# A change to a kernel

A Trainium2 kernel in raw Bass. Each change is traced through the code before it is run; then its result is given, and at the end why.

## The inputs

From the reference program:

~~~python
D_MODEL = 2048
BATCH = 1
SEQ = 256
DEPTH = 2
MIX_WIDTH = D_MODEL
N_MIXERS = 4
GROUP_WIDTH = MIX_WIDTH // N_MIXERS
FN_HEADS = 4
FN_HEAD_DIM = GROUP_WIDTH // FN_HEADS
S5_GROUP_CH = 16
S5_GROUPS = GROUP_WIDTH // S5_GROUP_CH
S5_STATE = 64
HEAD_DIM = 128
ATT_HEADS = GROUP_WIDTH // HEAD_DIM
KV_HEADS = ATT_HEADS // 2
Q_BLOCK = 128
GRID_W = 64
ROPE_THETA = 10000.0
AXIS_ROT_DIM = HEAD_DIM // 2
RW_HEAD_DIM = 64
RW_HEADS = GROUP_WIDTH // RW_HEAD_DIM
RW_DECAY_LORA = 32
RW_AICL_LORA = 32
RW_GATE_LORA = 96
RW_GN_EPS = 64e-5
PEER_HEADS = 8
PEER_KEY_DIM = 128
PEER_HALF = PEER_KEY_DIM // 2
PEER_N_KEYS = 128
PEER_EXPERTS = PEER_N_KEYS * PEER_N_KEYS
PEER_TOPK = 16
PEER_CHUNK = 128
NORM_EPS = 1e-6
COL_SIZES = (GROUP_WIDTH, GROUP_WIDTH, ATT_HEADS * HEAD_DIM, KV_HEADS * HEAD_DIM,
             KV_HEADS * HEAD_DIM, GROUP_WIDTH, GROUP_WIDTH, GROUP_WIDTH, GROUP_WIDTH)
PROJ_WIDTH = sum(COL_SIZES)
kernel_name = 'hymba_style_hybrid_encoder_peer'
~~~

The reference program's inputs, by name, type and shape:

~~~text
x: float32 [1, 256, 2048]
norm_mix: float32 [2, 2048]
w_in: float32 [2, 2048, 4096]
fourier_w: float32 [2, 512, 512]
s5_lam_re: float32 [2, 2, 32, 64]
s5_lam_im: float32 [2, 2, 32, 64]
s5_log_step: float32 [2, 2, 32]
s5_b_re: float32 [2, 2, 32, 64, 16]
s5_b_im: float32 [2, 2, 32, 64, 16]
s5_c_re: float32 [2, 2, 32, 16, 64]
s5_c_im: float32 [2, 2, 32, 16, 64]
s5_d: float32 [2, 32, 16]
s5_w_glu: float32 [2, 512, 512]
attn_q_norm: float32 [2, 128]
attn_k_norm: float32 [2, 128]
rwkv_mu: float32 [2, 4, 2, 512]
rwkv_w0: float32 [2, 2, 512]
rwkv_w1: float32 [2, 2, 512, 32]
rwkv_w2: float32 [2, 2, 32, 512]
rwkv_a0: float32 [2, 2, 512]
rwkv_a1: float32 [2, 2, 512, 32]
rwkv_a2: float32 [2, 2, 32, 512]
rwkv_g1: float32 [2, 512, 96]
rwkv_g2: float32 [2, 96, 512]
rwkv_k_k: float32 [2, 512]
rwkv_k_a: float32 [2, 512]
rwkv_r_k: float32 [2, 8, 64]
rwkv_ln_w: float32 [2, 512]
rwkv_ln_b: float32 [2, 512]
branch_norm: float32 [2, 2048]
w_out: float32 [2, 2048, 2048]
norm_ffn: float32 [2, 2048]
peer_w_query: float32 [2, 2048, 1024]
peer_sub_keys: float32 [2, 8, 2, 128, 64]
peer_u: float32 [2, 16384, 2048]
peer_v: float32 [2, 16384, 2048]
~~~

## The kernel

This version passes the check below. Parts that the changes do not touch are left out, as marked.

~~~python
import math
from contextlib import ExitStack
import numpy as np
import concourse.bass as bass
from concourse import mybir
P = 128
F32 = mybir.dt.float32
U32 = mybir.dt.uint32
ALU = mybir.AluOpType
ACT = mybir.ActivationFunctionType
AX = mybir.AxisListType
DEPTH, SEQ, D = 2, 256, 2048
TB = SEQ // P
KT = D // P
GW = 512
GT = GW // P
# ... lines 17 to 19 left out
HEAD = 128
SCALE = HEAD ** -0.5
S5P, S5C, S5G = 64, 16, 32
CH = 32
NCH = SEQ // CH
# ... lines 25 to 40 stand in the diff
                  ("r_k", 4), ("ln_w", 4), ("ln_b", 4), ("branch", 16), ("s5_d", 4), ("q_norm", 1), ("k_norm", 1)):
    ROWS[_name] = (sum(n for _, n in ROWS.values()), _n)
NROWS = sum(n for _, n in ROWS.values())
assert NROWS <= P
MIX_TABLES = ("rot", "cos", "sin", "dft_ch", "dft_seq")
def constants(mixing):
    p = np.arange(P)[:, None]
    q = np.arange(P)[None, :]
    parts = {"ident": p == q, "ones": np.ones((P, P)), "heads": p // RH == q // RH}
# ... lines 50 to 54 left out
    parts["cos"] = np.tile(np.cos(ang).T, (2, 1))
    parts["sin"] = np.tile(np.sin(ang).T, (2, 1))
# ... lines 57 to 60 left out
    parts["dft_seq"] = np.concatenate([np.cos(sq), -np.sin(sq)], 2).reshape(P, TB * 2 * SEQ)
    s16, s32 = p // 16 == q // 16, p // CH == q // CH
    parts["m16U"], parts["m16L"] = s16 & (q > p), s16 & (q < p)
    parts["mXU"], parts["mXL"] = s32 & ~s16 & (q > p), s32 & ~s16 & (q < p)
    parts["m32U"], parts["m32L"] = s32 & (q > p), s32 & (q < p)
# ... lines 66 to 71 stand in the diff
    parts["eps_kk"] = np.full((P, 1), 1e-12)
    parts["eps_gn"] = np.full((P, 1), 64e-5)
    parts = {k: v for k, v in parts.items() if (k in MIX_TABLES) == mixing}
    where, at = {}, 0
    for k, v in parts.items():
        where[k] = (at, at + v.shape[1])
        at += v.shape[1]
    return np.concatenate([np.asarray(v, np.float64) for v in parts.values()], 1).astype(np.float32), where
class Steps:
    def __init__(self, engine, own):
        self.engine, self.own, self.count = engine, own, {}
    def __call__(self, instruction, sem=None, wait=True):
        sem = self.own if sem is None else sem
        instruction.then_inc(sem, 1)
        self.count[sem.name] = self.count.get(sem.name, 0) + 1
        if wait:
            self.engine.wait_ge(sem, self.count[sem.name])
def build(nc, t, out):
    _, where = constants(False)
    whole = ExitStack()
    with whole:
        first_sem = []
        def sem(name):
            s = whole.enter_context(nc.semaphore(name))
            first_sem.append(s)
            return s
        def sb(stack, name, shape, dt=F32):
            return stack.enter_context(nc.sbuf_tensor(name, shape, dt))
        def ps(stack, name, shape, dt=F32):
            return stack.enter_context(nc.psum_tensor(name, shape, dt))
        x = sb(whole, "x", [P, TB, D])
# ... lines 103 to 121 stand in the diff
            ycT = sb(rw, "ycT", [P, 16, SEQ])
            low = nc.sbuf_base
            rwT = sb(rw, "rwT", [P, 16, SEQ])
            mix = ExitStack()
            mixT = sb(mix, "mixT", [P, 16, SEQ])
            mixers(nc, t, layer, sem, sb, ps, c, col, x, pcol, mus, mixT, rwT, ycT)
            mix.close()
            arena = sb(rw, "arena", [P, 9 * 1024])
            bank = ps(rw, "bank", [P, 8, 512])
            out_w = {"place": arena[:, 0:8192].rearrange("p (i k n) -> p i k n", i=2, k=HALF_K),
# ... lines 132 to 147 stand in the diff
                def _(sp):
                    for s in first_sem[kept:]:
                        sp.sem_clear(s)
        with nc.Block() as block:
            @block.sync
            def _(sp):
                sp.dma_start(out[0].rearrange("(b p) d -> p b d", p=P), x[:]).then_inc(stored, 16)
                sp.wait_ge(stored, 16)
# ... lines 156 to 161 left out
EL = 16
def mixers(nc, t, layer, sem, sb, ps, c, col, x, pcol, mus, mixT, rwT, ycT):
# ... lines 164 to 168 left out
    dve_own, act_own = sem("pj_dve"), sem("pj_act")
    raw_in, wglu_in, exp_ready, turn_mm, turn_out = [sem("s5_" + n) for n in ("raw_in", "wglu_in", "exp", "turn_mm",
                                                                             "turn_out")]
    table_ready, bu_mm, bu_used, x_ready, y_mm = [sem("s5_" + n) for n in ("table", "bu_mm", "bu_used", "x", "y_mm")]
    c_ready, pre_ready, gelu_ready, glu_mm, glu_out = [sem("s5_" + n) for n in ("c", "pre", "gelu", "glu_mm", "glu_out")]
    w_four_in, unit_mm, unit_out, sq_ready = sem("at_w_in"), sem("at_mm"), sem("at_out"), sem("at_sq")
    qn_ready, rope_ready, max_ready, exps_ready, prob_ready = [sem("at_" + n) for n in ("qn", "rope", "max", "exp", "prob")]
    with ExitStack() as st:
        _, table_at = constants(True)
        tables = sb(st, "mix_tables", [P, table_at["dft_seq"][1]])
        def mt(name, a=None, b=None):
            lo, hi = table_at[name]
            return tables[:, lo if a is None else lo + a:hi if b is None else lo + b]
        rows = sb(st, "pj_rows", [P, P])
# ... lines 183 to 186 left out
        hT = sb(st, "pj_hT", [P, KT, SEQ])
# ... lines 188 to 193 left out
        table = sb(st, "s5_table", [P, 2, 2, 1024])
# ... lines 195 to 198 left out
        bank = ps(st, "pj_bank", [P, 8, 512])
# ... lines 200 to 204 left out
        left = pieces_at(8)
        assert PARTS * left == PARTS_BEFORE + PARTS_BATCH * 8 and left == len(PIECES) - 3
        flat = lambda a: a.rearrange("p h n -> p (h n)")
# ... lines 208 to 223 left out
        with nc.Block() as block:
            def rows_load(engine, which):
                for name, src in which:
# ... lines 227 to 230 left out
                    engine.dma_start(rows[a:a + n, :], r.rearrange("(n p) -> n p", p=P)).then_inc(rows_in, 16)
            @block.sync
            def _(sp):
                rows_load(sp, ROW_SRC)
                for i, name in enumerate(("s5_lam_re", "s5_lam_im")):
                    sp.dma_start(srow[32 * i:32 * i + 32, :],
                                 t[name][layer].rearrange("d (g e) p -> (d g) (e p)", e=2)).then_inc(rows_in, 16)
                sp.dma_start(ls2[64:96, :], t["s5_log_step"][layer].rearrange("d (g e) -> (d g) e", e=2))\
                    .then_inc(rows_in, 16)
                for n, u in enumerate(PIECES):
                    if n == 2:
                        for i, name in enumerate(("s5_b_re", "s5_b_im")):
                            sp.dma_start(raw[:, i].rearrange("p (q h) -> p q h", q=32),
                                         t[name][layer].rearrange("d (g e) p h -> (e p) (d g) h", e=2)).then_inc(raw_in, 16)
                        for i, name in enumerate(("s5_c_re", "s5_c_im")):
                            sp.dma_start(raw[:, 2 + i].rearrange("p (q n) -> p q n", q=8),
                                         t[name][layer].rearrange("d (q g) h p -> (g h) (d q) p", q=GT)).then_inc(raw_in, 16)
# ... lines 248 to 259 left out
            def _(pe):
                mmul, tr = nc.tensor.matmul, nc.tensor.transpose
# ... lines 262 to 275 left out
                def parts(first, count):
# ... lines 277 to 291 left out
                for u in range(8):
# ... lines 293 to 295 left out
                    for q in range(4):
                        j = d * 4 + q
                        src = bexp[part][:, 4 * j:4 * j + 4, :].rearrange("p a b -> p (a b)") if which == 0 \
# ... lines 299 to 669 left out
    V, src = nc.vector, rwT[:, 4 * kind + i, :]
# ... lines 671 to 687 left out
        mm = nc.tensor.matmul(bank[:, out_bank(n) + b, :], ycT[:, kh * HALF_K + k, b * P:b * P + P], out_w["place"][:, i % 2, k, :],
                              start=(kh == 0 and k == 0), stop=(kh == 1 and k == HALF_K - 1), skip_group_check=True)
    if last == TB * HALF_K:
        mm.then_inc(out_w["used"], 1)
def rwkv(nc, t, layer, sem, sb, bank, c, col, mus, rwT, ycT, arena, out_w):
# ... lines 693 to 697 left out
    def at(events, i, name):
        return i * len(events) + events.index(name) + 1
# ... lines 700 to 703 left out
    state_mm, out_mm, state_ready, y_ready = sem("rw_state_mm"), sem("rw_out_mm"), sem("rw_state"), sem("rw_y_ready")
    norm_sq, norm_mm, norm_root = sem("rw_norm_sq"), sem("rw_norm_mm"), sem("rw_norm_root")
    stat_mm, root_ready, sqd_ready = sem("rw_stat_mm"), sem("rw_root"), sem("rw_sqd")
    dve_own, act_own, sq_d_ready = sem("rw_dve_own"), sem("rw_act_own"), sem("rw_sq_d")
    Q = 2 * GT
    with ExitStack() as st:
# ... lines 710 to 713 left out
        low = sb(st, "rw_low", [P, SEQ])
# ... lines 715 to 723 left out
        sr, sk, sv, kk = [sb(st, f"rw_{n}", [P, SEQ]) for n in ("sr", "sk", "sv", "kkn")]
        kq = sb(st, "rw_kq", [P, SEQ])
        kd, kb, Pc, IP, Pe, D1, BH, KH, wend, BTc = [sb(st, f"rw_{n}", [P, 2, SEQ]) for n in
                                                     ("kd", "kb", "pc", "ip", "pe", "d1", "bh", "kh", "wend", "btc")]
# ... lines 728 to 745 left out
        flat = lambda a: a.rearrange("p a s -> p (a s)")
# ... lines 747 to 750 left out
        with nc.Block() as block:
            @block.sync
            def _(sp):
                for d in range(2):
                    sp.dma_start(w1[:, :, 32 * d:32 * d + 32], t["rwkv_w1"][layer, d].rearrange("(k p) n -> p k n", p=P))\
                        .then_inc(w_in, 16)
                    sp.dma_start(w1[:, :, 64 + 32 * d:96 + 32 * d],
                                 t["rwkv_a1"][layer, d].rearrange("(k p) n -> p k n", p=P)).then_inc(w_in, 16)
                sp.dma_start(g1[:], t["rwkv_g1"][layer].rearrange("(k p) n -> p k n", p=P)).then_inc(w_in, 16)
                for d in range(2):
                    sp.dma_start(w2[32 * d:32 * d + 32, :], t["rwkv_w2"][layer, d]).then_inc(up_in, 16)
                    sp.dma_start(w2[64 + 32 * d:96 + 32 * d, :], t["rwkv_a2"][layer, d]).then_inc(up_in, 16)
                sp.dma_start(g2[:], t["rwkv_g2"][layer]).then_inc(up_in, 16)
                sp.wait_ge(pe_ev, at(PE_EV, GT - 1, "gh1"))
                for i in range(EARLY + 2):
                    if i >= 2:
                        sp.wait_ge(out_w["used"], i - 1)
                    out_piece(nc, t, layer, out_w, sp, i)
# ... lines 769 to 1035 left out
            def _(dve):
# ... lines 1037 to 1108 left out
                for i in range(GT):
# ... lines 1110 to 1124 left out
                            do(V.tensor_tensor(mats["W"][:, d], mats["NT"][:, d],
                                               c("ident").unsqueeze(1).to_broadcast([P, 4, P]), ALU.add), wait=False)
# ... lines 1127 to 1139 left out
                            do(V.tensor_tensor(jk(mats["W"], d), bank[:, (0 if name == "w4" else 4) + d, :],
                                               jk(mats["W"], d), ALU.add), dve_ev, wait=False)
# ... lines 1142 to 1165 left out
                    for d in range(2):
                        pe(f"gh{d}")
                        dst = G[:, ::-1, 2 * i + d, :] if d else G[:, :, 2 * i + d, :]
                        src = bank[:, 2:6, 0:256].rearrange("p q (b n) -> p b q n", b=TB)[:, :, :, 0:RH]
# ... lines 1170 to 1198 left out
                for k in range(12, KT):
                    do(V.scalar_tensor_tensor(ycT[:, k, :], ycT[:, k, :], col("branch", k), rstd_d[:], ALU.mult, ALU.mult),
                       wait=(k == KT - 1))
def query_piece(nc, t, layer, query, engine, h):
    engine.dma_start(query["w"][:, h % WRING], t["peer_w_query"][layer][:, h * P:(h + 1) * P]
                     .rearrange("(k p) n -> p k n", p=P)).then_inc(query["w_in"][h % WRING], 16)
def query_products(nc, query, bank, hT, h, first, last):
    for k in range(first, last):
        mm = nc.tensor.matmul(bank[:, h % 2, 0:SEQ], query["w"][:, h % WRING, k, :], hT[k // 4][:, k % 4, :], start=(k == 0),
                              stop=(k == KT - 1), skip_group_check=True)
    return mm
def route(nc, t, layer, sem, sb, bank, c, col, x, ycT, hT, query, out_w):
    small_in, x_added, turn_mm = sem("rt_small_in"), sem("rt_x"), sem("rt_turn_mm")
    sums_ready, sum_ready, rms_ready = sem("rt_sums"), sem("rt_sum"), sem("rt_rms")
    hT_ready, sk_mm, sk_out = sem("rt_hT"), sem("rt_sk_mm"), sem("rt_sk_out")
    dve_own, act_own = sem("rt_dve"), sem("rt_act")
    with ExitStack() as st:
        sk, skT, rms, squares = query["sk"], query["skT"], query["rms"], query["squares"]
        ssq = sb(st, "rt_ssq", [P, 2, 4])
        with nc.Block() as block:
            @block.sync
            def _(sp):
                sp.dma_start(sk[:], t["peer_sub_keys"][layer].rearrange("h e k d -> k h e d")).then_inc(small_in, 16)
                for i in range(EARLY + 2, len(OUT_PIECES)):
                    sp.wait_ge(out_w["used"], i - 1)
                    out_piece(nc, t, layer, out_w, sp, i)
                for h in range(WRING):
                    query_piece(nc, t, layer, query, sp, h)
            @block.tensor
            def _(pe):
                tr = nc.tensor.transpose
                def turn(g):
                    pe.wait_ge(x_added, 2 * g + 2)
# ... lines 1232 to 1236 left out
                for i in range(EARLY, len(OUT_PIECES)):
                    if i == len(OUT_PIECES) - 2:
                        pe.wait_ge(small_in, 16)
                        pe.wait_ge(x_added, 2)
# ... lines 1241 to 1250 left out
                pe.wait_ge(query["w_in"][0], 16)
# ... lines 1252 to 1257 left out
            def _(act):
                do = Steps(act, act_own)
                A = nc.scalar
                for g in range(4):
                    if g == 2:
                        act.wait_ge(sk_mm, 1)
                        for i in range(2):
                            do(A.copy(skT[:, 4 * i:4 * i + 4].rearrange("p h k -> p (h k)"), bank[:, 6 + i, :]), sk_out)
                    for b in range(TB):
                        act.wait_ge(x_added, 2 * g + b + 1)
                        do(A.activation(squares[:], x[:, b, g * GW:(g + 1) * GW], ACT.Square,
                                        accum_out=ssq[:, b, g:g + 1]), sums_ready)
                act.wait_ge(sum_ready, 1)
                do(A.activation(rms[:, 1], rms[:, 0], ACT.Sqrt, scale=1.0 / D, bias=c("eps")), rms_ready)
            @block.vector
            def _(dve):
                do = Steps(dve, dve_own)
                V = nc.vector
                def turned(g):
                    dve.wait_ge(turn_mm, g + 1)
                    a = 6 if g == 3 else out_bank(g)
                    do(V.tensor_tensor(hT[g].rearrange("p k (b s) -> p b k s", b=TB),
                                       bank[:, a:a + 2, :].rearrange("p b (k s) -> p b k s", k=4),
                                       col("norm_ffn", 4 * g, 4).unsqueeze(1).unsqueeze(3).to_broadcast([P, TB, 4, P]),
                                       ALU.mult), hT_ready)
                for g in range(4):
                    if g == 3:
                        turned(0)
                        turned(1)
                    dve.wait_ge(out_w["used"], 5 + g)
                    for b in range(TB):
                        xs = x[:, b, g * GW:(g + 1) * GW]
                        do(V.tensor_tensor(xs, bank[:, out_bank(g) + b, :], xs, ALU.add), x_added)
                turned(2)
                turned(3)
                dve.wait_ge(sums_ready, 8)
# ... lines 1294 to 1300 stand in the diff
    best_ready, exp_ready, picks_ready, picks_mm, picks_out = [sem("ex_" + n) for n in ("best", "exp", "picks", "picks_mm",
# ... lines 1302 to 1329 stand in the diff
                def u_tile(i, slot, free):
                    if free is not None:
                        sp.wait_ge(tile_mm, free)
                    sp.dma_start(ring[:, slot, :], t["peer_uT"][layer, i].rearrange("p k e -> p (k e)"))\
                        .then_inc(tile_in[slot], 16)
# ... lines 1335 to 1338 left out
                for h in range(WRING, PEER_H):
                    sp.wait_ge(q_mm, h - WRING + 1)
# ... lines 1341 to 1350 left out
                for i in range(ahead):
                    v_tile(i, (TILES + i) % SLOTS, TILES + i + 1 - SLOTS)
                with sp.Fori(0, (TILES - ahead) // SLOTS) as lap:
                    for e in range(SLOTS):
# ... lines 1355 to 1360 stand in the diff
                def scores(h):
                    pe.wait_ge(q_out, h + 1)
                    if h:
                        pe.wait_ge(score_out, 2 * h)
# ... lines 1365 to 1370 left out
                for h in range(PEER_H):
                    pe.wait_ge(query["w_in"][h % WRING], 16 * (h // WRING + 1))
                    query_products(nc, query, bank, hT, h, 0 if h else 12, KT).then_inc(q_mm, 1)
                    if h == 4:
# ... lines 1375 to 1377 left out
                        mm.then_inc(rms_mm, 1)
                    if h != 1:
                        scores(max(h - 1, 0))
                scores(PEER_H - 1)
                def tile(j):
# ... lines 1383 to 1434 stand in the diff
                def scores_out(h):
                    act.wait_ge(score_mm, h + 1)
                    for b in range(TB):
                        A.activation(score[:, b * PEER_H + h], bank[:, 2:4, b * P:b * P + P], ACT.Copy,
                                     scale=query["rms"][:, 2, b:b + 1]).then_inc(score_out, 1)
                for h in range(PEER_H):
                    act.wait_ge(q_mm, h + 1)
                    A.copy(qT[:, h % 2, :], bank[:, h % 2, 0:SEQ]).then_inc(q_out, 1)
                    if h != 1:
                        scores_out(max(h - 1, 0))
# ... lines 1445 to 1479 stand in the diff
                V = nc.vector
                def top16(values, out_v, out_i):
                    rest = left[:, 0:values.shape[-1]]
                    do(V.max(out_v[:, 0:8], values))
# ... lines 1484 to 1487 left out
                def find(b, h):
                    dve.wait_ge(score_out, 2 * h + 2)
                    for i in range(2):
                        top16(score[:, b * PEER_H + h, i, :], top_v[:, i, :], top_i[:, i, :])
                    do(V.tensor_copy(top_f[:], top_i[:]), wait=False)
                    two = [P, TOPK, TOPK]
                    do(V.tensor_tensor(cand[:], top_v[:, 0].unsqueeze(2).to_broadcast(two),
                                       top_v[:, 1].unsqueeze(1).to_broadcast(two), ALU.add))
                    raw = picks[:, b, 2, h, :]
                    top16(cand[:].rearrange("p i j -> p (i j)"), raw, pos[:])
                    do(V.tensor_scalar(half_u[:, 0], pos[:], 4, None, ALU.logical_shift_right), wait=False)
                    do(V.tensor_scalar(half_u[:, 1], pos[:], 15, None, ALU.bitwise_and))
                    do(V.tensor_copy(half_f[:], half_u[:]))
                    three = [P, 2, TOPK, TOPK]
                    do(V.tensor_tensor(hot[:], half_f[:].unsqueeze(3).to_broadcast(three),
                                       c("iota", 0, TOPK).unsqueeze(1).unsqueeze(1).to_broadcast(three), ALU.is_equal))
                    do(V.tensor_tensor(hot[:], hot[:], top_f[:].unsqueeze(2).to_broadcast(three), ALU.mult))
                    do(V.tensor_reduce(picks[:, b, 0:2, h, :], hot[:], AX.X, ALU.add))
                def over_best(b):
                    g = picks[:, b, 2]
                    do(V.tensor_tensor(best[:, b], g, g[:, :, 0:1].to_broadcast([P, PEER_H, TOPK]), ALU.subtract), best_ready,
# ... lines 1509 to 1519 stand in the diff
                        V.tensor_scalar(hot2[:, g % 2, i, :], c("iota"), picksT[:, 1, n:n + 1], None, ALU.is_equal)
# ... lines 1521 to 1569 stand in the diff
        "branch_norm", "w_out", "norm_ffn", "peer_w_query", "peer_sub_keys", "peer_u", "peer_v"]
def kernel(**inputs):
# ... lines 1572 to 1578 stand in the diff
    t = {n[3:]: nc.dram_tensor(n, a.shape, mybir.dt.from_np(a.dtype), kind="ExternalInput").ap() for n, a in arrays.items()}
    out = nc.dram_tensor("out_x", (1, SEQ, D), F32, kind="ExternalOutput").ap()
    build(nc, t, out)
    r = run_bass_kernel_spmd(nc, [arrays], core_ids=[0])
    return r.results[0]["out_x"]
~~~

## The check

Each version is built for the chip and then run in the instruction-level simulator with its race detector on. The run must end, and the outputs must be finite and agree with the reference within bounds. A version can fail by a data race, a semaphore race, a deadlock, NaN or inf, wrong values, a read of memory that it has not written, or a refusal by the build. The simulator fills memory that was never written with NaN and refuses most reads of bytes that still belong to an earlier tile.

## Change 1, to the kernel above

~~~diff
--- before.py
+++ after.py
@@ -25,16 +25,24 @@
 CPB = P // CH
 RH = 64
 PEER_H, KEYS, TOPK = 8, 128, 16
+EXPERTS = KEYS * KEYS
 HALF_K = 8
 WRING = 3
 TILES = KEYS
 SLOTS = 3
+RING = 4
+SET, SETS, STEPS = 32, 3, 32
+DENSE = SEQ - SET * SETS
+ROWS_IN = SETS * 2 * STEPS
 GROUP = 4
-GROUPS = SEQ // GROUP
-FIRST = 60
-A_BANKS = (4, 5, 6)
-G_BANKS = (7, 0, 1)
-OUT_BANKS = (0, 1, 2, 3, 7, 6, 4, 5)
+GROUPS = DENSE // GROUP
+FIRST = 64
+BEFORE = 30
+WIDEN_0, EXPS_1, WIDEN_1, FOLD_0 = 2, 16, 90, 114
+WIDEN_2, FOLD_1, FOLD_1_AT = 36, 80, 152
+A_BANKS = (4, 5, 3)
+G_BANKS = (0, 1, 2)
+OUT_BANKS = (0, 1, 2, 3, 4, 5)
 T_A, T_B, T_Q, T_K, T_V, T_R, T_RK, T_RV, T_RZ = 0, 4, 8, 12, 14, 16, 20, 24, 28
 ROWS = {}
 for _name, _n in (("norm_mix", 16), ("norm_ffn", 16), ("mu", 32), ("w0", 8), ("a0", 8), ("k_k", 4), ("k_a", 4),
@@ -66,6 +74,7 @@
     parts["m32Ui"], parts["m32Li"] = s32 & (q >= p), s32 & (q <= p)
     parts["ident64"] = (p % RH) == np.arange(RH)[None, :]
     parts["iota"] = np.tile(np.arange(KEYS)[None, :], (P, 1))
+    parts["fold"] = (p % SET) == np.arange(SET)[None, :]
     parts["even"] = (p // S5C) % 2 == 0
     parts["odd"] = (p // S5C) % 2 == 1
     parts["eps"] = np.full((P, 1), NORM_EPS)
@@ -103,19 +112,25 @@
         consts = sb(whole, "consts", [P, where["eps_gn"][1]])
         pcol = sb(whole, "pcol", [P, NROWS])
         mus = sb(whole, "mus", [P, 16])
+        layer_base = sb(whole, "layer_base", [P, 1])
         def c(name, a=None, b=None):
             lo, hi = where[name]
             return consts[:, lo if a is None else lo + a:hi if b is None else lo + b]
         def col(name, i=0, n=1):
             at = ROWS[name][0] + i
             return pcol[:, at:at + n]
-        loaded, stored = sem("loaded"), sem("stored")
+        loaded, base_set, stored = sem("loaded"), sem("base_set"), sem("stored")
         with nc.Block() as block:
             @block.sync
             def _(sp):
                 sp.dma_start(consts[:], t["consts"]).then_inc(loaded, 16)
                 sp.dma_start(x[:], t["x"][0].rearrange("(b p) d -> p b d", p=P)).then_inc(loaded, 16)
                 sp.wait_ge(loaded, 32)
+            @block.vector
+            def _(dve):
+                dve.memset(layer_base[:], 0.0).then_inc(base_set, 1)
+                dve.wait_ge(base_set, 1)
+        row_in = [sem(f"row_in{i}") for i in range(RING)]
         kept = len(first_sem)
         with nc.Fori(0, DEPTH) as layer:
             rw = ExitStack()
@@ -132,16 +147,15 @@
                      "in": [sem(f"out_w_in{i}") for i in range(2)], "used": sem("out_w_used")}
             rwkv(nc, t, layer, sem, sb, bank, c, col, mus, rwT, ycT, arena, out_w)
             KB = 1024
-            W = nc.alloc_sbuf_tensor_at("ex_W", [P, TILES, SEQ], F32, offset=low)
-            under = sb(rw, "under_W", [P, (low + 128 * KB - nc.sbuf_base) // 4])
-            at = lambda name, shape, kb, dt=F32: nc.alloc_sbuf_tensor_at(name, shape, dt, offset=int(low + kb * KB))
-            query = {"w": at("query_w", [P, WRING, KT, P], 52), "skT": at("skT", [P, PEER_H, KEYS], 76),
-                     "sk": at("rt_sk", [P, PEER_H, 2, KEYS // 2], 80), "squares": at("rt_squares", [P, GW], 84),
+            W = nc.alloc_sbuf_tensor_at("ex_W", [P, TILES, DENSE], F32, offset=low)
+            sb(rw, "under_W", [P, (low + 80 * KB - nc.sbuf_base) // 4])
+            at = lambda name, shape, kb: nc.alloc_sbuf_tensor_at(name, shape, F32, offset=low + kb * KB)
+            query = {"w": at("query_w", [P, WRING, KT, P], 56), "skT": at("skT", [P, PEER_H, KEYS], 4),
+                     "sk": at("rt_sk", [P, PEER_H, 2, KEYS // 2], 0), "squares": at("rt_squares", [P, GW], 8),
                      "rms": sb(rw, "rms", [P, 3, TB]), "w_in": [sem(f"query_in{i}") for i in range(WRING)]}
-            score = at("score", [P, TB * PEER_H, 2, KEYS], 112)
             hT = [ycT[:, 4 * g:4 * g + 4] for g in range(4)]
             route(nc, t, layer, sem, sb, bank, c, col, x, ycT, hT, query, out_w)
-            experts(nc, t, layer, sem, sb, at, bank, c, x, hT, score, query, W)
+            experts(nc, t, layer, sem, sb, bank, c, x, hT, query, W, low, layer_base, row_in)
             rw.close()
             with nc.Block() as block:
                 @block.sync
@@ -1294,7 +1308,9 @@
                 do(V.tensor_reduce(rms[:, 0], ssq[:], AX.X, ALU.add), sum_ready)
                 dve.wait_ge(rms_ready, 1)
                 do(V.reciprocal(rms[:, 2], rms[:, 1]))
-def experts(nc, t, layer, sem, sb, at, bank, c, x, hT, score, query, W):
+def served(j):
+    return BEFORE + max(j - FIRST + 1, 0) * 9 // 10
+def experts(nc, t, layer, sem, sb, bank, c, x, hT, query, W, low, layer_base, row_in):
     q_mm, q_out, score_mm, score_out = [sem("ex_" + n) for n in ("q_mm", "q_out", "score_mm", "score_out")]
     rms_wide, rms_mm, h_scaled = sem("ex_rms_wide"), sem("ex_rms_mm"), sem("ex_h_scaled")
     tile_in, tile_mm, tile_out = [sem(f"ex_tile_in{i}") for i in range(SLOTS)], sem("ex_tile_mm"), sem("ex_tile_out")
@@ -1302,28 +1318,44 @@
                                                                                      "picks_out")]
     hot_ready, gates_mm, gates_put, gates_times, tile_times = [sem("ex_" + n) for n in ("hot", "gates_mm", "gates_put",
                                                                                       "gates_times", "tile_times")]
-    out_mm, x_added, dve_own = sem("ex_out_mm"), sem("ex_x_added"), sem("ex_dve")
+    four_ready, rows_ready, place_free, dots_ready, gelu_ready, sums_ready = [sem("ex_" + n) for n in ("four", "rows", "place_free", "dots",
+                                                                                          "gelu", "sums")]
+    wide_mm, wide_out, fold_mm, fold_added = [sem("ex_" + n) for n in ("wide_mm", "wide_out", "fold_mm", "fold_added")]
+    out_mm, out_out, back_mm, x_added, dve_own = [sem("ex_" + n) for n in ("out_mm", "out_out", "back_mm", "x_added", "dve")]
     with ExitStack() as st:
+        at = lambda name, shape, kb, dt=F32: nc.alloc_sbuf_tensor_at(name, shape, dt, offset=int(low + kb * 1024))
+        qT, wide = at("ex_qT", [P, 2, SEQ], 10), at("ex_rms_w", [P, TB, P], 12)
+        score = at("score", [P, TB * PEER_H, 2, KEYS], 40)
         ring = sb(st, "ex_tile", [P, SLOTS, KT * P])
-        picksT = sb(st, "ex_picksT", [P, 3, SEQ])
+        place = sb(st, "ex_row", [P, RING, D])
+        h_wide = sb(st, "ex_h_wide", [P, D])
+        four = sb(st, "ex_four", [P, 4, P])
+        scratch = nc.sbuf_base
+        sums = sb(st, "ex_sums", [P, D])
         hot1 = sb(st, "ex_hot1", [P, 2, GROUP, KEYS])
+        before_hot = nc.sbuf_base
         hot2 = sb(st, "ex_hot2", [P, 2, GROUP, KEYS])
-        act_w = sb(st, "ex_gelu", [P, 2, SEQ])
-        qT = at("ex_qT", [P, 2, SEQ], 86)
-        wide = at("ex_rms_w", [P, TB, P], 88)
-        left = at("ex_left", [P, 256], 90)
-        cand = at("ex_cand", [P, TOPK, TOPK], 91)
-        hot = at("ex_match", [P, 2, TOPK, TOPK], 92)
-        picks = at("ex_picks", [P, TB, 3, PEER_H, TOPK], 94)
-        small = 97
-        top_v = at("ex_top_v", [P, 2, TOPK], small)
-        top_i = at("ex_top_i", [P, 2, TOPK], small + 0.125, U32)
-        top_f = at("ex_top_f", [P, 2, TOPK], small + 0.25)
-        pos = at("ex_pos", [P, TOPK], small + 0.375, U32)
-        half_u = at("ex_half_u", [P, 2, TOPK], small + 0.5, U32)
-        half_f = at("ex_half_f", [P, 2, TOPK], small + 0.625)
-        best = at("ex_best", [P, TB, PEER_H, TOPK], 99)
-        total = at("ex_total", [P, TB, 2, PEER_H], small + 0.75)
+        act_w = sb(st, "ex_gelu", [P, 2, DENSE])
+        picksT = sb(st, "ex_picksT", [P, 3, DENSE])
+        rows = sb(st, "ex_rows", [P, SETS, STEPS], U32)
+        share_w = sb(st, "ex_share", [P, SETS, STEPS])
+        dot, dot_gelu = sb(st, "ex_dot", [P, STEPS]), sb(st, "ex_dot_gelu", [P, STEPS])
+        weight = sb(st, "ex_weight", [P, STEPS])
+        over = lambda name, shape, kb, dt=F32: nc.alloc_sbuf_tensor_at(name, shape, dt, offset=int(scratch + kb * 1024))
+        left, cand = over("ex_left", [P, 256], 0), over("ex_cand", [P, TOPK, TOPK], 1)
+        hot = over("ex_match", [P, 2, TOPK, TOPK], 2)
+        rows_f = over("ex_rows_f", [P, PEER_H, TOPK], 4)
+        top_v = over("ex_top_v", [P, 2, TOPK], 5)
+        top_i = over("ex_top_i", [P, 2, TOPK], 5.125, U32)
+        top_f = over("ex_top_f", [P, 2, TOPK], 5.25)
+        pos = over("ex_pos", [P, TOPK], 5.375, U32)
+        half_u = over("ex_half_u", [P, 2, TOPK], 5.5, U32)
+        half_f = over("ex_half_f", [P, 2, TOPK], 5.625)
+        total = over("ex_total", [P, TB, 2, PEER_H], 5.75)
+        picks = nc.alloc_sbuf_tensor_at("ex_picks", [P, TB, 3, PEER_H, TOPK], F32, offset=before_hot)
+        best = nc.alloc_sbuf_tensor_at("ex_best", [P, TB, PEER_H, TOPK], F32, offset=before_hot + 3072)
+        outT = W[:, 0:KT, :]
+        tables = [t[n].rearrange("l e d -> (l e) d") for n in ("peer_u", "peer_v")]
         with nc.Block() as block:
             @block.sync
             def _(sp):
@@ -1355,6 +1387,17 @@
                         v_tile(lap * SLOTS + (ahead + e), e, lap * SLOTS + (TILES + ahead + e + 1 - SLOTS))
                 for i in range(ahead + (TILES - ahead) // SLOTS * SLOTS, TILES):
                     v_tile(i, (TILES + i) % SLOTS, TILES + i + 1 - SLOTS)
+            @block.gpsimd
+            def _(pool):
+                pool.wait_ge(rows_ready, SETS * 4)
+                for n in range(ROWS_IN):
+                    s, table, step = n // (2 * STEPS), n // STEPS % 2, n % STEPS
+                    if n >= RING:
+                        pool.wait_ge(place_free, n - RING + 1)
+                    nc.gpsimd.indirect_dma_start(
+                        out=place[:, n % RING, :], out_offset=None, in_=tables[table][:, :],
+                        in_offset=bass.IndirectOffsetOnAxis(ap=rows[:, s, step:step + 1], axis=0))\
+                        .then_inc(row_in[n % RING], 16)
             @block.tensor
             def _(pe):
                 mmul, tr = nc.tensor.matmul, nc.tensor.transpose
@@ -1383,52 +1426,96 @@
                     pe.wait_ge(tile_in[j % SLOTS], 16 * (j // SLOTS + 1))
                     if j >= len(A_BANKS):
                         pe.wait_ge(tile_out, j - len(A_BANKS) + 1)
-                    o = bank[:, A_BANKS[j % len(A_BANKS)], 0:SEQ]
+                    elif j == 2:
+                        pe.wait_ge(score_out, TB * PEER_H)
+                    o = bank[:, A_BANKS[j % len(A_BANKS)], 0:DENSE]
                     for k in range(KT):
                         if j == 0 and k % 4 == 0:
                             pe.wait_ge(h_scaled, k // 4 + 1)
-                        mm = mmul(o, ring[:, j % SLOTS, k * P:k * P + P], hT[k // 4][:, k % 4, :], start=(k == 0),
+                        mm = mmul(o, ring[:, j % SLOTS, k * P:k * P + P], hT[k // 4][:, k % 4, 0:DENSE], start=(k == 0),
                                   stop=(k == KT - 1))
                     mm.then_inc(tile_mm, 1)
                 def gates(g):
                     pe.wait_ge(hot_ready, g + 1)
                     if g >= len(G_BANKS):
                         pe.wait_ge(gates_times, g - len(G_BANKS) + 1)
-                        pe.wait_ge(gates_put, g - len(G_BANKS) + 1)
                     for i in range(GROUP):
                         mm = mmul(bank[:, G_BANKS[g % len(G_BANKS)], i * KEYS:i * KEYS + KEYS], hot2[:, g % 2, i, :],
                                   hot1[:, g % 2, i, :], start=(i == 0), stop=True, skip_group_check=True)
                     mm.then_inc(gates_mm, 1)
+                def widen(s, g):
+                    pe.wait_ge(four_ready, 4 * s + g + 1)
+                    if g >= 2:
+                        pe.wait_ge(wide_out, 4 * s + g - 1)
+                    elif s == 1:
+                        pe.wait_ge(*((picks_out, 1), (wide_out, 4))[g])
+                    elif s == 2:
+                        pe.wait_ge(fold_added, 3 + g)
+                    for k in range(4):
+                        mm = tr(bank[:, 6 + g % 2, k * P:k * P + P], four[:, k, :], c("ident"))
+                    mm.then_inc(wide_mm, 1)
+                def fold(s, n):
+                    pe.wait_ge(sums_ready, s + 1)
+                    r = slice(SET * (s + 1), SET * (s + 2))
+                    if n >= 2:
+                        pe.wait_ge(fold_added, 4 * s + n - 1)
+                    elif s < 2:
+                        pe.wait_ge(wide_out, (7, 11)[s] + n)
+                    else:
+                        pe.wait_ge(fold_added, 7 + n)
+                    mmul(bank[r, 6 + n % 2, :], c("fold"), sums[:, n * GW:n * GW + GW], start=True, stop=True)\
+                        .then_inc(fold_mm, 1)
                 for j in range(TILES):
+                    if 0 <= j - WIDEN_0 < 4:
+                        widen(0, j - WIDEN_0)
                     if j == FIRST - 2:
                         pe.wait_ge(picks_ready, TB)
+                        pe.wait_ge(wide_out, 3)
                         for i in range(3):
                             for b in range(TB):
-                                mm = tr(bank[:, 2 + i // 2, (i % 2 * TB + b) * P:(i % 2 * TB + b + 1) * P],
-                                        picks[:, b, i].rearrange("p h k -> p (h k)"), c("ident"))
+                                n = min(P, DENSE - b * P)
+                                mm = tr(bank[:, 6, i * DENSE + b * P:i * DENSE + b * P + n],
+                                        picks[0:n, b, i].rearrange("p h k -> p (h k)"), c("ident")[0:n, 0:n])
                         mm.then_inc(picks_mm, 1)
                     if 0 <= j - FIRST < GROUPS:
                         gates(j - FIRST)
+                    if 0 <= j - WIDEN_1 < 4:
+                        widen(1, j - WIDEN_1)
+                    if 0 <= j - FOLD_0 < 4:
+                        fold(0, j - FOLD_0)
                     tile(j)
-                pe.wait_ge(picks_out, 2)
                 pe.wait_ge(gates_times, GROUPS)
-                pe.wait_ge(gates_put, GROUPS)
                 for j in range(TILES):
                     i = TILES + j
                     pe.wait_ge(tile_in[i % SLOTS], 16 * (i // SLOTS + 1))
                     if j >= FIRST:
                         pe.wait_ge(tile_times, j - FIRST + 1)
-                    for b in range(TB):
-                        for n in range(4):
-                            at_ = OUT_BANKS[4 * b + n]
-                            if j == 0 and at_ in A_BANKS:
-                                pe.wait_ge(tile_out, TILES)
-                            mm = mmul(bank[:, at_, :], W[:, j, b * P:b * P + P], ring[:, i % SLOTS, n * GW:n * GW + GW],
-                                      start=(j == 0), stop=(j == TILES - 1))
-                            if j == TILES - 1:
-                                mm.then_inc(out_mm, 1)
+                    if 0 <= j - WIDEN_2 < 4:
+                        widen(2, j - WIDEN_2)
+                    if j - FOLD_1 in (0, 2, 4, 6):
+                        fold(1, (j - FOLD_1) // 2)
+                    for m in range(KT):
+                        at_, lo = OUT_BANKS[m // 3], m % 3 * DENSE
+                        if j == 0 and m % 3 == 0 and at_ in A_BANKS:
+                            pe.wait_ge(tile_out, TILES)
+                        mm = mmul(bank[:, at_, lo:lo + DENSE], ring[:, i % SLOTS, m * P:m * P + P], W[:, j, :],
+                                  start=(j == 0 and m % 3 == 0), stop=(j == TILES - 1), skip_group_check=True)
+                        if j == TILES - 1 and (m % 3 == 2 or m == KT - 1):
+                            mm.then_inc(out_mm, 1)
                     if j < TILES - 1:
                         mm.then_inc(tile_mm, 1)
+                for n in range(4):
+                    fold(2, n)
+                for n in range(2 * 4):
+                    g, b = divmod(n, 2)
+                    count = min(P, DENSE - b * P)
+                    pe.wait_ge(out_out, max((4 * g + 3) // 3, n % 6 if n < 6 else 0) + 1)
+                    if n >= 6:
+                        pe.wait_ge(x_added, n - 5)
+                    for k in range(4):
+                        mm = tr(bank[0:count, OUT_BANKS[n % 6], k * P:k * P + P], outT[:, 4 * g + k, b * P:b * P + count],
+                                c("ident"))
+                    mm.then_inc(back_mm, 1)
             @block.scalar
             def _(act):
                 A = nc.scalar
@@ -1445,35 +1532,66 @@
                 scores_out(PEER_H - 1)
                 def tile(j):
                     act.wait_ge(tile_mm, j + 1)
-                    a = bank[:, A_BANKS[j % len(A_BANKS)], 0:SEQ]
-                    n = min(max(j - FIRST + 1, 0) * GROUP, SEQ)
+                    a = bank[:, A_BANKS[j % len(A_BANKS)], 0:DENSE]
+                    n = min(max(j - FIRST + 1, 0) * GROUP, DENSE)
                     if n:
                         if j >= FIRST + 2:
                             act.wait_ge(tile_times, j - FIRST - 1)
                         last = A.activation(act_w[:, j % 2, 0:n], a[:, 0:n], ACT.Gelu)
-                    if n < SEQ:
-                        last = A.activation(W[:, j, n:SEQ], a[:, n:SEQ], ACT.Gelu)
+                    if n < DENSE:
+                        last = A.activation(W[:, j, n:DENSE], a[:, n:DENSE], ACT.Gelu)
                     last.then_inc(tile_out, 1)
                 def exps(b):
-                    act.wait_ge(best_ready, b + 1)
+                    act.wait_ge(best_ready, 2 - b)
                     A.activation(picks[:, b, 2].rearrange("p h k -> p (h k)"), best[:, b].rearrange("p h k -> p (h k)"),
                                  ACT.Exp).then_inc(exp_ready, 1)
+                def four_times(s, g):
+                    a = DENSE + SET * s
+                    A.copy(four[:].rearrange("p k (q s) -> p k q s", q=4),
+                           hT[g][:, :, a:a + SET].unsqueeze(2).to_broadcast([P, 4, 4, SET])).then_inc(four_ready, 1)
+                def widened(s, g):
+                    if s and g == 0:
+                        act.wait_ge(dots_ready, s)
+                    act.wait_ge(wide_mm, 4 * s + g + 1)
+                    A.copy(h_wide[:, g * GW:g * GW + GW], bank[:, 6 + g % 2, :]).then_inc(wide_out, 1)
+                    if g < 3:
+                        four_times(s, g + 1)
+                def weigh(s):
+                    act.wait_ge(dots_ready, s + 1)
+                    A.activation(dot_gelu[:], dot[:], ACT.Gelu).then_inc(gelu_ready, 1)
                 for j in range(TILES):
-                    if j == FIRST // 2:
+                    if j == EXPS_1:
+                        exps(1)
+                    if j == FIRST - 4:
                         exps(0)
                     if j == FIRST - 2:
-                        exps(1)
                         act.wait_ge(picks_mm, 1)
-                        for i in range(2):
-                            n = 2 - i
-                            A.copy(picksT[:, 2 * i:2 * i + n].rearrange("p a s -> p (a s)"), bank[:, 2 + i, 0:n * SEQ])\
-                                .then_inc(picks_out, 1)
+                        A.copy(picksT[:].rearrange("p a s -> p (a s)"), bank[:, 6, 0:3 * DENSE]).then_inc(picks_out, 1)
                     g = j - FIRST
                     if 0 <= g < GROUPS:
                         act.wait_ge(gates_mm, g + 1)
                         src = bank[:, G_BANKS[g % len(G_BANKS)], :].rearrange("p (c e) -> p e c", c=GROUP)
                         A.copy(W[:, j:TILES, GROUP * g:GROUP * g + GROUP], src[:, j:TILES, :]).then_inc(gates_put, 1)
+                    for s, first in enumerate((WIDEN_0, WIDEN_1)):
+                        if j == first - 1:
+                            if s == 0:
+                                act.wait_ge(h_scaled, 4)
+                            four_times(s, 0)
+                        if 0 <= j - first < 4:
+                            widened(s, j - first)
                     tile(j)
+                    if served(j - 1) < STEPS <= served(j):
+                        weigh(0)
+                weigh(1)
+                four_times(2, 0)
+                for g in range(4):
+                    widened(2, g)
+                weigh(2)
+                for i in range(6):
+                    act.wait_ge(out_mm, i + 1)
+                    n = min(3, KT - 3 * i)
+                    A.copy(outT[:, 3 * i:3 * i + n, :].rearrange("p a s -> p (a s)"), bank[:, OUT_BANKS[i], 0:n * DENSE])\
+                        .then_inc(out_out, 1)
             @block.vector
             def _(dve):
                 do = Steps(dve, dve_own)
@@ -1509,11 +1627,26 @@
                        wait=False)
                 def share(b):
                     g = picks[:, b, 2]
-                    dve.wait_ge(exp_ready, b + 1)
+                    dve.wait_ge(exp_ready, 2 - b)
                     do(V.tensor_reduce(total[:, b, 0], g, AX.X, ALU.add))
                     do(V.reciprocal(total[:, b, 1], total[:, b, 0]))
                     do(V.tensor_tensor(g, g, total[:, b, 1].unsqueeze(2).to_broadcast([P, PEER_H, TOPK]), ALU.mult),
-                       picks_ready, wait=False)
+                       picks_ready)
+                own = lambda s: slice(SET * (s + 1), SET * (s + 2))
+                quarter = lambda q: slice(SET * q, SET * q + SET)
+                def rows_of():
+                    do(V.scalar_tensor_tensor(rows_f[:], picks[:, 1, 0], float(KEYS), picks[:, 1, 1], ALU.mult, ALU.add))
+                    flat = rows_f[:].rearrange("p h k -> p (h k)")
+                    for s in range(SETS):
+                        for q in range(4):
+                            V.tensor_scalar(rows[quarter(q), s, :], flat[own(s), STEPS * q:STEPS * q + STEPS],
+                                            layer_base[own(s), :], None, ALU.add).then_inc(rows_ready, 1)
+                def shares_of():
+                    flat = picks[:, 1, 2].rearrange("p h k -> p (h k)")
+                    for s in range(SETS):
+                        for q in range(4):
+                            do(V.tensor_copy(share_w[quarter(q), s, :], flat[own(s), STEPS * q:STEPS * q + STEPS]),
+                               wait=(s == SETS - 1 and q == 3))
                 def one_hot(g):
                     for i in range(GROUP):
                         n = GROUP * g + i
@@ -1521,49 +1654,92 @@
                         mm = V.tensor_scalar(hot1[:, g % 2, i, :], c("iota"), picksT[:, 0, n:n + 1],
                                              picksT[:, 2, n:n + 1], ALU.is_equal, ALU.mult)
                     mm.then_inc(hot_ready, 1)
+                def serve(n):
+                    s, table, step = n // (2 * STEPS), n // STEPS % 2, n % STEPS
+                    row = place[:, n % RING, :]
+                    if step == 0 and table == 0:
+                        dve.wait_ge(wide_out, 4 * s + 4)
+                    if step == 0 and table == 1:
+                        dve.wait_ge(gelu_ready, s + 1)
+                        do(V.tensor_tensor(weight[:], dot_gelu[:], share_w[:, s, :], ALU.mult))
+                        if s:
+                            dve.wait_ge(fold_mm, 4 * s)
+                    dve.wait_ge(row_in[n % RING], layer * (16 * ROWS_IN // RING) + 16 * (n // RING + 1))
+                    if table == 0:
+                        V.tensor_tensor_reduce(out=row, in0=row, in1=h_wide[:], scale=1.0, scalar=0.0, op0=ALU.mult,
+                                               op1=ALU.add, accum_out=dot[:, step:step + 1]).then_inc(place_free, 1)
+                    elif step == 0:
+                        V.tensor_scalar(sums[:], row, weight[:, 0:1], None, ALU.mult).then_inc(place_free, 1)
+                    else:
+                        dve.wait_ge(place_free, n)
+                        V.scalar_tensor_tensor(sums[:], row, weight[:, step:step + 1], sums[:], ALU.mult, ALU.add)\
+                            .then_inc(place_free, 1)
+                    if step == STEPS - 1:
+                        dve.wait_ge(place_free, n + 1)
+                        dve.sem_inc(sums_ready if table else dots_ready, 1)
+                def fold_add(s, n):
+                    dve.wait_ge(fold_mm, 4 * s + n + 1)
+                    xs = x[own(s), 1, n * GW:n * GW + GW]
+                    V.tensor_tensor(xs, bank[own(s), 6 + n % 2, :], xs, ALU.add).then_inc(fold_added, 1)
                 for b in range(TB):
                     do(V.tensor_copy(wide[:, b, :], query["rms"][:, 2, b:b + 1].to_broadcast([P, P])),
                        rms_wide if b else None, wait=False)
-                find(0, 0)
-                dve.wait_ge(rms_mm, 1)
-                dve.wait_ge(q_mm, PEER_H)
-                for g in range(4):
-                    do(V.tensor_tensor(hT[g], hT[g], bank[:, 7, 0:SEQ].unsqueeze(1).to_broadcast([P, 4, SEQ]), ALU.mult),
-                       h_scaled, wait=False)
-                for h in range(1, PEER_H):
-                    find(0, h)
-                over_best(0)
                 for h in range(PEER_H):
                     find(1, h)
+                    if h == 4:
+                        dve.wait_ge(rms_mm, 1)
+                        dve.wait_ge(q_mm, PEER_H)
+                        for g in range(4):
+                            do(V.tensor_tensor(hT[g], hT[g], bank[:, 7, 0:SEQ].unsqueeze(1).to_broadcast([P, 4, SEQ]),
+                                               ALU.mult), h_scaled, wait=False)
+                over_best(1)
+                rows_of()
+                for h in range(PEER_H):
+                    find(0, h)
                     if h == 3:
-                        share(0)
-                over_best(1)
-                share(1)
-                dve.wait_ge(picks_out, 2)
+                        share(1)
+                        shares_of()
+                    for n in range(2 * h, 2 * h + 2):
+                        serve(n)
+                over_best(0)
+                for n in range(2 * PEER_H, served(FIRST - 1)):
+                    serve(n)
+                share(0)
+                dve.wait_ge(picks_out, 1)
                 one_hot(0)
                 one_hot(1)
-                def tile(j):
-                    n = min((j - FIRST + 1) * GROUP, SEQ)
+                for j in range(FIRST, TILES):
+                    g = j - FIRST
+                    if 0 <= j - FOLD_0 < 4:
+                        fold_add(0, j - FOLD_0)
+                    if g < GROUPS:
+                        dve.wait_ge(gates_put, g + 1)
+                        dve.wait_ge(tile_out, j)
+                        src = bank[:, G_BANKS[g % len(G_BANKS)], :].rearrange("p (c e) -> p e c", c=GROUP)
+                        w = W[:, 0:j, GROUP * g:GROUP * g + GROUP]
+                        V.tensor_tensor(w, w, src[:, 0:j, :], ALU.mult).then_inc(gates_times, 1)
+                    n = min((g + 1) * GROUP, DENSE)
                     dve.wait_ge(tile_out, j + 1)
                     V.tensor_tensor(W[:, j, 0:n], W[:, j, 0:n], act_w[:, j % 2, 0:n], ALU.mult).then_inc(tile_times, 1)
-                for g in range(GROUPS):
-                    j = FIRST + g
-                    dve.wait_ge(gates_put, g + 1)
-                    dve.wait_ge(tile_out, j)
-                    src = bank[:, G_BANKS[g % len(G_BANKS)], :].rearrange("p (c e) -> p e c", c=GROUP)
-                    w = W[:, 0:j, GROUP * g:GROUP * g + GROUP]
-                    V.tensor_tensor(w, w, src[:, 0:j, :], ALU.mult).then_inc(gates_times, 1)
-                    tile(j)
                     if g + 2 < GROUPS:
                         one_hot(g + 2)
-                for j in range(FIRST + GROUPS, TILES):
-                    tile(j)
-                for b in range(TB):
-                    for n in range(4):
-                        dve.wait_ge(out_mm, 4 * b + n + 1)
-                        xs = x[:, b, n * GW:n * GW + GW]
-                        do(V.tensor_tensor(xs, bank[:, OUT_BANKS[4 * b + n], :], xs, ALU.add), x_added, wait=False)
-                dve.wait_ge(x_added, 2 * 4)
+                    for n in range(served(j - 1), served(j)):
+                        serve(n)
+                for n in range(served(TILES - 1), ROWS_IN):
+                    if n - FOLD_1_AT in (0, 2, 4, 6):
+                        fold_add(1, (n - FOLD_1_AT) // 2)
+                    serve(n)
+                for n in range(4):
+                    fold_add(2, n)
+                for n in range(2 * 4):
+                    g, b = divmod(n, 2)
+                    count = min(P, DENSE - b * P)
+                    dve.wait_ge(back_mm, n + 1)
+                    xs = x[0:count, b, g * GW:g * GW + GW]
+                    V.tensor_tensor(xs, bank[0:count, OUT_BANKS[n % 6], :], xs, ALU.add).then_inc(x_added, 1)
+                V.tensor_scalar(layer_base[:], layer_base[:], float(EXPERTS), None, ALU.add).then_inc(x_added, 1)
+                dve.wait_ge(x_added, 2 * 4 + 1)
+                dve.wait_ge(fold_added, 4 * SETS)
 _INS = ["x", "norm_mix", "w_in", "fourier_w", "s5_lam_re", "s5_lam_im", "s5_log_step", "s5_b_re", "s5_b_im", "s5_c_re",
         "s5_c_im", "s5_d", "s5_w_glu", "attn_q_norm", "attn_k_norm", "rwkv_mu", "rwkv_w0", "rwkv_w1", "rwkv_w2", "rwkv_a0",
         "rwkv_a1", "rwkv_a2", "rwkv_g1", "rwkv_g2", "rwkv_k_k", "rwkv_k_a", "rwkv_r_k", "rwkv_ln_w", "rwkv_ln_b",
@@ -1572,7 +1748,7 @@
     import concourse.bacc as bacc
     from concourse.bass_utils import run_bass_kernel_spmd
     nc = bacc.Bacc("TRN2", target_bir_lowering=False, num_devices=1)
-    arrays = {f"in_{n}": np.ascontiguousarray(inputs[n]) for n in _INS if n != "peer_u"}
+    arrays = {f"in_{n}": np.ascontiguousarray(inputs[n]) for n in _INS}
     u = np.asarray(inputs["peer_u"]).reshape(DEPTH, TILES, KEYS, KT, P)
     arrays["in_peer_uT"] = np.ascontiguousarray(u.transpose(0, 1, 4, 3, 2))
     arrays["in_consts"], arrays["in_mix_tables"] = constants(False)[0], constants(True)[0]
~~~

### Trace

1. Hunks in order.
- Constants: DENSE=256-96=160, GROUPS=40, ROWS_IN=192, FIRST=64, new bank tables.
- `fold` constant, 32 columns.
- `layer_base`, `base_set` and four `row_in` semaphores, created before `kept`.
- W shrinks to [P,128,160]; sk, skT, squares, query w and score move.
- experts: new semaphores, place ring, h_wide, four, sums, overlays on scratch and hot2.
- gpsimd block: indirect gathers.
- PE: widen, fold, 160-column tiles, transposed output, back transposes.
- ACT: four_times, widened, weigh, outT copies.
- DVE: rows_of, shares_of, serve, fold_add, reordered find, merged tile loop.
- `peer_u` becomes an input.

2. Space in bytes. Visible consts columns: 384+1024+64+128+32+5=1637, so 6548. low = 16384+6548+488+64+4+16384 = 39872. W adds 81920, giving 121792; rms 24; ring 24576; place 32768; h_wide 8192; four 2048; sums 8192; hot1 and hot2 8192; act_w 1280; picksT 1920; rows, share 768; dots and weight 384. Total 210136 against about 212,800. It fits by about 2,600, small padding included. Left-out constant lines could add to this, but the named tables there belong to the mixing set.

3. Overlays at low. Relative KiB: sk 0-4, skT 4-8, squares 8-10, qT 10-12, wide 12-13, score 40-56, query w 56-80; arena spans 16-52. Does the query load in route hit the out weights at 16-48? No, it starts at 56. Does sk hit a live rwT? The rwkv block has ended. Score is written in experts, after route's block.
W row j lies at 0.625j KiB. Row 64 begins at 40, exactly score. ACT first writes there at j=64; at j=62 it passes `act.wait_ge(picks_mm, 1)`, behind `picks_ready` 2, behind every find. Rows 0-63 cover qT and wide, whose PE reads precede tile_mm. These close.

4. Overlays on scratch: left 0-1, cand 1-2, hot 2-4, rows_f 4-4.5, small ones to 5.875, inside sums' 8 KiB. sums is first written at n=32. Before the main loop only n<30 is served, and share(0) is done by then. picks 3072 + best 1024 = hot2's 4096; one_hot waits `picks_out` 1, after the transposes. Share copies have already completed by a waited step.

5. Gathers. n=0..3 issue after rows_ready 12. n=4 waits place_free 1, n=191 waits 188. Could two DMAs share one row_in count in flight? DMA n+4 starts after serve(n), which waited the full count of DMA n, so no. Per layer each slot gets 48*16=768; `layer * (16 * ROWS_IN // RING)` is 768 and the semaphore is not cleared. Layer 1, n=0 waits 784. Right. The index is key0*128+key1+layer*16384, below 32768 and exact in fp32; hot1 takes picks 0 as tile and hot2 picks 1 as partition, the same numbering. layer_base is set by memset and waited; its update is waited by x_added 9.

6. Tokens. own(s)=32(s+1) of block 1 is token 160+32s, equal to DENSE+SET*s. `four` repeats these four times; its transposes put (q s) on partitions, matching rows and share_w. The scalar operand uses own(s), the same quadrant as its input.

7. Banks 6 and 7. widen(0,1) writes bank 7, last read by h_scaled; tile(0) has waited h_scaled 4. Picks transposes fill 480 columns of bank 6 after wide_out 3. widen(1,0) waits picks_out, widen(1,1) wide_out 4. fold(0,0) waits 7, fold(0,1) waits 8. widen(2,g) waits fold_added 3+g; fold(1,n) waits 11+n; fold(2,n) waits 7+n. Each names the last reader of its own bank.
Bank 3 for tile 2 waits score_out 16. Gate banks 0, 1, 2 follow q_out and score_out. The removed gates_put wait: gates_times g is issued after DVE waited gates_put, so the order survives.

8. Deadlock through serve. served(65)=31, served(66)=32. DVE reaches n=31 in iteration 66, needing only tile_out 67; ACT does weigh(0) after tile(66), which supplies that. At j=102 n=64 needs wide_out 8, given by ACT at j=93. ACT at 90 needs dots_ready 1, given at 66. served(101)=64, so sums_ready 1 precedes PE's fold at 114. served(127)=87.
After the loop DVE serves 87-95, and dots_ready 2 frees weigh(1), then n=96. fold_mm 4 is long past. n=128 needs wide_out 12, from PE at second-phase j=39. fold(1,2) at j=84 needs fold_added 5, from DVE at n=152, whose predecessors 128-151 need no later PE work. n=160 needs fold_mm 8 and gelu_ready 3; ACT reaches weigh(2) without waiting out_mm. No cycle.

9. Is `sums` overwritten while folded? s=1 step 0 waits fold_mm 4, s=2 waits 8. Each accumulate waits place_free n, so the Vector read-after-write that the Trainium skill's VectorE page warns of is covered. h_wide rewrites wait dots_ready s; `four` rewrites follow wide_mm; dot rewrites follow gelu_ready.

10. Early waits. exps(1) waits best_ready 1, set by over_best(1); exps(0) waits 2. share(1) waits exp_ready 1, share(0) waits 2. ACT at j=16 needs nothing DVE issues after it; at j=60 best_ready 2 follows find(0,7), whose serves need only wide_out 4. PE stops at 62, past tile 60.

11. Output accumulation. m=0,1,2 share bank 0 at columns 0, 160, 320; only m=0 at j=0 starts. Does the shared bank lose a partial sum? The Trainium skill's PSUM page says start clears the whole bank's bits and later unset columns overwrite; here one start, issued first, then disjoint columns. j=127 adds correctly. out_mm rises at m=2,5,8,11,14,15: six, as ACT waits. Banks 3-5 wait tile_out 128, banks 0-2 gates_times 40.
outT overwrites W rows 0-15 after the last product of its bank, long after those rows were read. Back n=0 waits out_out 2 (chunks 0-5), n=4 waits 5, n=5 waits 6, n=6 waits x_added 1 for bank 0. b=1 gives 32 rows, disjoint from own(s).

12. Fold operand: lhsT [128,32], rhs [128,512], output partitions 32, 64 or 96. The TensorE page allows column tiles at these starts. picks[0:32] with a 32x32 identity gives [128,32]. DVE adds start at the same quadrant in both operands.

13. Dense gates. At j=64 ACT copies rows 64-127 of columns 0-3, DVE multiplies rows 0-63 after tile_out 64, then row 64 columns 0-3 by act_w. At j=103 n=160; later j multiply whole rows. one_hot(g+2) follows gates_put g+1, so its half is free.

14. Nothing found fails. The riskiest new access is the row ring, closed by `pool.wait_ge(place_free, n - RING + 1)` with the layer-scaled row_in wait; next is fold's bank sharing, closed by the waits in step 7. Remaining doubt lies with the builder's view of indirect DMA and the thin space margin. The forecast is a pass.

Verdict before the run: it passes the check (chance of passing: 83 in 100).

### Result

The version passed the check. It also gave the right result on a Trainium2 chip.

## Why change 1 passed

A near version deadlocked:

~~~text
DeadlockException: Deadlock detected!
simulate(): machine quiescent with 25 timeline(s) still parked — deadlock:
  core 0 I-11194: parked on SemWait { wait: SyncWait { sync_type: semaphore, id: 198, ant_name: Some("ex_tile_mm"), wait_mode: sem_ge_imm, wait_value: Some(115), wait_reg: None }, receive_overhead_ns: 4 }
  core 0 I-12721: parked on SemWait { wait: SyncWait { sync_type: semaphore, id: 199, ant_name: Some("ex_tile_out"), wait_mode: sem_ge_imm, wait_value: Some(115), wait_reg: None }, receive_overhead_ns: 7 }
[cut]
~~~

From that version to this one (the hunks that bear on the fault; 7 others are left out):

~~~diff
--- before.py
+++ after.py
@@ -1455,16 +1455,15 @@
                         mm = tr(bank[:, 6 + g % 2, k * P:k * P + P], four[:, k, :], c("ident"))
                     mm.then_inc(wide_mm, 1)
-                def fold(s):
+                def fold(s, n):
                     pe.wait_ge(sums_ready, s + 1)
                     r = slice(SET * (s + 1), SET * (s + 2))
-                    for n in range(4):
-                        if n >= 2:
-                            pe.wait_ge(fold_added, 4 * s + n - 1)
-                        elif s < 2:
-                            pe.wait_ge(wide_out, (7, 11)[s] + n)
-                        else:
-                            pe.wait_ge(fold_added, 7 + n)
-                        mmul(bank[r, 6 + n % 2, :], c("fold"), sums[:, n * GW:n * GW + GW], start=True, stop=True)\
-                            .then_inc(fold_mm, 1)
+                    if n >= 2:
+                        pe.wait_ge(fold_added, 4 * s + n - 1)
+                    elif s < 2:
+                        pe.wait_ge(wide_out, (7, 11)[s] + n)
+                    else:
+                        pe.wait_ge(fold_added, 7 + n)
+                    mmul(bank[r, 6 + n % 2, :], c("fold"), sums[:, n * GW:n * GW + GW], start=True, stop=True)\
+                        .then_inc(fold_mm, 1)
                 for j in range(TILES):
                     if 0 <= j - WIDEN_0 < 4:
@@ -1483,6 +1482,6 @@
                     if 0 <= j - WIDEN_1 < 4:
                         widen(1, j - WIDEN_1)
-                    if j == FOLD_0:
-                        fold(0)
+                    if 0 <= j - FOLD_0 < 4:
+                        fold(0, j - FOLD_0)
                     tile(j)
                 pe.wait_ge(gates_times, GROUPS)
@@ -1678,9 +1678,8 @@
                         dve.wait_ge(place_free, n + 1)
                         dve.sem_inc(sums_ready if table else dots_ready, 1)
-                def fold_add(s):
-                    for n in range(4):
-                        dve.wait_ge(fold_mm, 4 * s + n + 1)
-                        xs = x[own(s), 1, n * GW:n * GW + GW]
-                        V.tensor_tensor(xs, bank[own(s), 6 + n % 2, :], xs, ALU.add).then_inc(fold_added, 1)
+                def fold_add(s, n):
+                    dve.wait_ge(fold_mm, 4 * s + n + 1)
+                    xs = x[own(s), 1, n * GW:n * GW + GW]
+                    V.tensor_tensor(xs, bank[own(s), 6 + n % 2, :], xs, ALU.add).then_inc(fold_added, 1)
                 for b in range(TB):
                     do(V.tensor_copy(wide[:, b, :], query["rms"][:, 2, b:b + 1].to_broadcast([P, P])),
@@ -1712,4 +1711,6 @@
                 for j in range(FIRST, TILES):
                     g = j - FIRST
+                    if 0 <= j - FOLD_0 < 4:
+                        fold_add(0, j - FOLD_0)
                     if g < GROUPS:
                         dve.wait_ge(gates_put, g + 1)
@@ -1723,13 +1724,12 @@
                     if g + 2 < GROUPS:
                         one_hot(g + 2)
-                    if j == FOLD_0 + 2:
-                        fold_add(0)
                     for n in range(served(j - 1), served(j)):
                         serve(n)
                 for n in range(served(TILES - 1), ROWS_IN):
-                    if n == FOLD_1_AT:
-                        fold_add(1)
+                    if n - FOLD_1_AT in (0, 2, 4, 6):
+                        fold_add(1, (n - FOLD_1_AT) // 2)
                     serve(n)
-                fold_add(2)
+                for n in range(4):
+                    fold_add(2, n)
                 for n in range(2 * 4):
                     g, b = divmod(n, 2)
~~~

The place most easily broken is the first fold, which runs inside the tile loop. Banks 6 and 7 alternate, so the third product waits for the Vector engine's first add: `pe.wait_ge(fold_added, 4 * s + n - 1)`, value 1 for s=0, n=2.

The near version placed all four products before tile 114 (`if j == FOLD_0`), while the adds came in iteration 116 (`if j == FOLD_0 + 2: fold_add(0)`). TensorE stopped before tile 114. ScalarE therefore waited for `ex_tile_mm` 115 and VectorE for `ex_tile_out` 115, the two waits printed. The TensorE wait itself is in the cut part, so that leg comes from the code.

Now `if 0 <= j - FOLD_0 < 4` puts one product before each of tiles 114 to 117, and one add at the top of the same VectorE iteration. Product 2, at tile 116, needs add 0. VectorE reaches add 0 once iteration 113 is done, with `ex_tile_out` at 114 and `fold_mm` at 1, and both need only TensorE work that stands before the wait at 116. Product 3, at 117, needs add 1, at the top of iteration 115.

The deciding rule comes from the code: a wait in an in-order stream may depend only on work the other streams can reach without anything behind that wait. The message confirms the stall.

The trace in hindsight. The forecast was right. Step 8 should have decided it, and its "No cycle" holds, but for the fold at 114 it checked only `sums_ready` 1. It never ran `fold_added` 1 at tile 116 and 2 at tile 117 against the adds in iterations 114 and 115, which is where the near version hung. Step 7 quoted the bank waits for n below 2 only.

Step 10 is false: "whose serves need only wide_out 4". Each serve also waits for its `row_in` count, and `share(1)`, which stands between serves 5 and 6, waits for `exp_ready` 1; neither closes a cycle. Step 8's "needing only tile_out 67" is too narrow in the same way: iteration 66 also waits for `gates_put` 3, and the serve for its `row_in` count, again without a cycle.

The space sum, 210136 bytes with about 2,600 spare, recounts, and step 2 admits that left-out constant lines were not seen. The pass settles the two doubts of step 14: the space margin and the indirect DMA build.

To carry over. When several products alternate over two banks and wait for another engine's drains, compare the loop trip of each wait with the trip in which the drain is issued, and check that the drain needs no tile queued behind the wait.
